# Reordering the start-up RMS-norm pipeline across PE, ACT and DVE, with an early Sqrt activation and a later ACT copy-back in the output phases

A Trainium2 kernel in raw Bass, reviewed for correctness before it was run.

## The reference

~~~python
import math
import jax, jax.numpy as jnp
from jax import lax
import numpy as np
D_MODEL = 1024
BATCH = 1
SEQ = 1024
DEPTH = 1
DEC_BATCH = 1
DEC_SEQ = 32
PAST_LEN = 512
CHUNK = 64
N_HEADS = 16
N_KV_HEADS = 4
HEAD_DIM = 64
GROUP = N_HEADS // N_KV_HEADS
ROT_DIM = HEAD_DIM // 4
ROPE_THETA = 500000.0
WINDOW = 128
WIN_CHUNKS = WINDOW // CHUNK
ATTN_SCALE = HEAD_DIM ** -0.5
LRU_WIDTH = D_MODEL
LRU_BLOCKS = 16
LRU_BLOCK_DIM = LRU_WIDTH // LRU_BLOCKS
LRU_C = 8.0
CONV_W = 4
D_FF = -(-8 * D_MODEL // (3 * 256)) * 256
Q_W = N_HEADS * HEAD_DIM
KV_W = N_KV_HEADS * HEAD_DIM
N_IN = Q_W + 2 * KV_W + 2 * LRU_WIDTH + 2 * D_MODEL
IN_SPLITS = (Q_W, Q_W + KV_W, Q_W + 2 * KV_W, Q_W + 2 * KV_W + LRU_WIDTH, Q_W + 2 * KV_W + 2 * LRU_WIDTH)
RMS_EPS = 1e-6
NEG_INF = -1e30
kernel_name = "hybrid_swa_sink_rglru_streaming_step"
def rms_norm(x, g):
    x32 = x.astype(jnp.float32)
    y = x32 * lax.rsqrt(jnp.mean(x32 * x32, axis=-1, keepdims=True) + RMS_EPS)
    return (y * g.astype(jnp.float32)).astype(x.dtype)
def partial_rope(x, positions):
    freqs = ROPE_THETA ** (-jnp.arange(0, ROT_DIM, 2, dtype=jnp.float32) / ROT_DIM)
    ang = positions.astype(jnp.float32)[:, None] * freqs[None, :]
    cos = jnp.cos(ang)[None, :, None, :]
    sin = jnp.sin(ang)[None, :, None, :]
    xr = x[..., :ROT_DIM].astype(jnp.float32)
    x1, x2 = xr[..., : ROT_DIM // 2], xr[..., ROT_DIM // 2:]
    rot = jnp.concatenate([x1 * cos - x2 * sin, x2 * cos + x1 * sin], axis=-1)
    return jnp.concatenate([rot.astype(x.dtype), x[..., ROT_DIM:]], axis=-1)
def sink_attend(q, k, v, mask, sinks):
    s = jnp.einsum('bnqkgd,bnskd->bnkgqs', q, k).astype(jnp.float32) * ATTN_SCALE
    s = jnp.where(mask[None, :, None, None, :, :], s, NEG_INF)
    sink = sinks.astype(jnp.float32).reshape(N_KV_HEADS, GROUP)[:, :, None, None]
    m = jnp.maximum(jnp.max(s, axis=-1, keepdims=True), sink)
    p = jnp.exp(s - m)
    den = jnp.sum(p, axis=-1, keepdims=True) + jnp.exp(sink - m)
    p = (p / den).astype(v.dtype)
    return jnp.einsum('bnkgqs,bnskd->bnqkgd', p, v)
def shift_chunks(xb, j):
    if j == 0:
        return xb
    return jnp.concatenate([jnp.zeros_like(xb[:, :j]), xb[:, :-j]], axis=1)
def banded_window_attention(q, k, v, sinks):
    B, T = q.shape[:2]
    nc = T // CHUNK
    qb = q.reshape(B, nc, CHUNK, N_KV_HEADS, GROUP, HEAD_DIM)
    kb = k.reshape(B, nc, CHUNK, N_KV_HEADS, HEAD_DIM)
    vb = v.reshape(B, nc, CHUNK, N_KV_HEADS, HEAD_DIM)
    shifts = list(range(WIN_CHUNKS - 1, -1, -1))
    kk = jnp.concatenate([shift_chunks(kb, j) for j in shifts], axis=2)
    vv = jnp.concatenate([shift_chunks(vb, j) for j in shifts], axis=2)
    cidx = jnp.arange(nc)
    mask = jnp.concatenate(
        [jnp.broadcast_to((cidx >= j)[:, None, None], (nc, CHUNK, CHUNK)) for j in shifts], axis=-1)
    o = sink_attend(qb, kk, vv, mask, sinks)
    return o.reshape(B, T, N_HEADS, HEAD_DIM)
def cached_window_attention(q, k, v, k_cache, v_cache, sinks, positions):
    B, T = q.shape[:2]
    kk = jnp.concatenate([k_cache.astype(k.dtype), k], axis=1)
    vv = jnp.concatenate([v_cache.astype(v.dtype), v], axis=1)
    kpos = PAST_LEN - WINDOW + jnp.arange(WINDOW + T)
    qc = positions // CHUNK
    kc = kpos // CHUNK
    mask = (kc[None, :] > qc[:, None] - WIN_CHUNKS) & (kc[None, :] <= qc[:, None])
    o = sink_attend(q.reshape(B, 1, T, N_KV_HEADS, GROUP, HEAD_DIM), kk[:, None], vv[:, None], mask[None], sinks)
    return o.reshape(B, T, N_HEADS, HEAD_DIM), kk[:, -WINDOW:], vv[:, -WINDOW:]
def lin_combine(left, right):
    a1, b1 = left
    a2, b2 = right
    return a1 * a2, a2 * b1 + b2
def rg_lru(xc, h0, w_rg, b_rg, w_ig, b_ig, lru_lambda, stream_start):
    B, T, _ = xc.shape
    xb = xc.reshape(B, T, LRU_BLOCKS, LRU_BLOCK_DIM)
    r = jax.nn.sigmoid((jnp.einsum('btnd,nde->btne', xb, w_rg).reshape(B, T, LRU_WIDTH) + b_rg).astype(jnp.float32))
    i = jax.nn.sigmoid((jnp.einsum('btnd,nde->btne', xb, w_ig).reshape(B, T, LRU_WIDTH) + b_ig).astype(jnp.float32))
    log_a = -LRU_C * r * jax.nn.softplus(-lru_lambda.astype(jnp.float32))
    a = jnp.exp(log_a)
    mult = jnp.sqrt(-jnp.expm1(2.0 * log_a))
    if stream_start:
        mult = mult.at[:, 0].set(1.0)
    b = mult * i * xc.astype(jnp.float32)
    b = b.at[:, 0].add(a[:, 0] * h0.astype(jnp.float32))
    _, h = lax.associative_scan(lin_combine, (a, b), axis=1)
    return h.astype(xc.dtype), h[:, -1].astype(xc.dtype)
def trunk_layer(x, positions, k_cache, v_cache, conv_state, h0, stream_start,
                attn_norm, w_in, q_norm, k_norm, sinks, conv_w, conv_b, w_rg, b_rg, w_ig, b_ig,
                lru_lambda, w_attn_out, w_lru_out, w_o, ffn_norm, w_gate_up, w_down):
    B, T, _ = x.shape
    xn = rms_norm(x, attn_norm)
    z = xn @ w_in
    q, k, v, xl, yg, gl = jnp.split(z, IN_SPLITS, axis=-1)
    q = partial_rope(rms_norm(q.reshape(B, T, N_HEADS, HEAD_DIM), q_norm), positions)
    k = partial_rope(rms_norm(k.reshape(B, T, N_KV_HEADS, HEAD_DIM), k_norm), positions)
    v = v.reshape(B, T, N_KV_HEADS, HEAD_DIM)
    if k_cache is None:
        o = banded_window_attention(q, k, v, sinks)
        k_buf, v_buf = k[:, -WINDOW:], v[:, -WINDOW:]
    else:
        o, k_buf, v_buf = cached_window_attention(q, k, v, k_cache, v_cache, sinks, positions)
    attn_branch = o.reshape(B, T, Q_W) @ w_attn_out
    xp = jnp.concatenate([conv_state.astype(xl.dtype), xl], axis=1)
    xc = conv_b + xp[:, 0:T] * conv_w[0]
    for j in range(1, CONV_W):
        xc = xc + xp[:, j:j + T] * conv_w[j]
    new_conv = xp[:, -(CONV_W - 1):]
    h, h_last = rg_lru(xc, h0, w_rg, b_rg, w_ig, b_ig, lru_lambda, stream_start)
    lru_branch = (h * jax.nn.gelu(yg)) @ w_lru_out
    g_a, g_b = jnp.split(jax.nn.sigmoid(gl), 2, axis=-1)
    x = x + (g_a * attn_branch + g_b * lru_branch) @ w_o
    gate, up = jnp.split(rms_norm(x, ffn_norm) @ w_gate_up, 2, axis=-1)
    x = x + (jax.nn.silu(gate) * up) @ w_down
    return x, k_buf, v_buf, new_conv, h_last
def setup_inputs(seed: int = 0) -> dict:
    key = jax.random.key(seed)
    ks = jax.random.split(key, 26)
    f32 = jnp.float32
    nrm = lambda k, shape, s: jax.random.normal(k, shape, f32) * s
    u = jax.random.uniform(ks[16], (DEPTH, LRU_WIDTH), f32, minval=0.9, maxval=0.999)
    base = u ** (1.0 / LRU_C)
    lru_lambda = jnp.log(base) - jnp.log1p(-base)
    return {
        "x_prompt": nrm(ks[0], (BATCH, SEQ, D_MODEL), 1.0),
        "x_sample": nrm(ks[1], (DEC_BATCH, DEC_SEQ, D_MODEL), 1.0),
        "cache_k": nrm(ks[2], (DEPTH, DEC_BATCH, WINDOW, N_KV_HEADS, HEAD_DIM), 1.0),
        "cache_v": nrm(ks[3], (DEPTH, DEC_BATCH, WINDOW, N_KV_HEADS, HEAD_DIM), 1.0),
        "state_conv": nrm(ks[4], (DEPTH, DEC_BATCH, CONV_W - 1, LRU_WIDTH), 1.0),
        "state_lru": nrm(ks[5], (DEPTH, DEC_BATCH, LRU_WIDTH), 0.5),
        "attn_norm": 1.0 + nrm(ks[6], (DEPTH, D_MODEL), 0.05),
        "w_in": nrm(ks[7], (DEPTH, D_MODEL, N_IN), D_MODEL ** -0.5),
        "q_norm": 1.0 + nrm(ks[8], (DEPTH, HEAD_DIM), 0.05),
        "k_norm": 1.0 + nrm(ks[9], (DEPTH, HEAD_DIM), 0.05),
        "sinks": nrm(ks[10], (DEPTH, N_HEADS), 0.5),
        "conv_w": nrm(ks[11], (DEPTH, CONV_W, LRU_WIDTH), CONV_W ** -0.5),
        "conv_b": nrm(ks[12], (DEPTH, LRU_WIDTH), 0.01),
        "w_rg": nrm(ks[13], (DEPTH, LRU_BLOCKS, LRU_BLOCK_DIM, LRU_BLOCK_DIM), LRU_BLOCK_DIM ** -0.5),
        "b_rg": nrm(ks[14], (DEPTH, LRU_WIDTH), 0.01),
        "w_ig": nrm(ks[15], (DEPTH, LRU_BLOCKS, LRU_BLOCK_DIM, LRU_BLOCK_DIM), LRU_BLOCK_DIM ** -0.5),
        "b_ig": nrm(ks[17], (DEPTH, LRU_WIDTH), 0.01),
        "lru_lambda": lru_lambda,
        "w_attn_out": nrm(ks[18], (DEPTH, Q_W, D_MODEL), Q_W ** -0.5),
        "w_lru_out": nrm(ks[19], (DEPTH, LRU_WIDTH, D_MODEL), LRU_WIDTH ** -0.5),
        "w_o": nrm(ks[20], (DEPTH, D_MODEL, D_MODEL), D_MODEL ** -0.5),
        "ffn_norm": 1.0 + nrm(ks[21], (DEPTH, D_MODEL), 0.05),
        "w_gate_up": nrm(ks[22], (DEPTH, D_MODEL, 2 * D_FF), D_MODEL ** -0.5),
        "w_down": nrm(ks[23], (DEPTH, D_FF, D_MODEL), D_FF ** -0.5),
    }
def reference(x_prompt, x_sample, cache_k, cache_v, state_conv, state_lru,
              attn_norm, w_in, q_norm, k_norm, sinks, conv_w, conv_b, w_rg, b_rg, w_ig, b_ig,
              lru_lambda, w_attn_out, w_lru_out, w_o, ffn_norm, w_gate_up, w_down):
    Bp, Tp, _ = x_prompt.shape
    Bs, Ts, _ = x_sample.shape
    pos_p = jnp.arange(Tp)
    pos_s = PAST_LEN + jnp.arange(Ts)
    conv0 = jnp.zeros((Bp, CONV_W - 1, LRU_WIDTH), x_prompt.dtype)
    h0 = jnp.zeros((Bp, LRU_WIDTH), x_prompt.dtype)
    xp, xs = x_prompt, x_sample
    kp_l, vp_l, cp_l, hp_l = [], [], [], []
    ks_l, vs_l, cs_l, hs_l = [], [], [], []
    for l in range(DEPTH):
        w = (attn_norm[l], w_in[l], q_norm[l], k_norm[l], sinks[l], conv_w[l], conv_b[l], w_rg[l], b_rg[l],
             w_ig[l], b_ig[l], lru_lambda[l], w_attn_out[l], w_lru_out[l], w_o[l], ffn_norm[l],
             w_gate_up[l], w_down[l])
        xp, kb, vb, cb, hb = trunk_layer(xp, pos_p, None, None, conv0, h0, True, *w)
        kp_l.append(kb); vp_l.append(vb); cp_l.append(cb); hp_l.append(hb)
        xs, kb, vb, cb, hb = trunk_layer(xs, pos_s, cache_k[l], cache_v[l], state_conv[l], state_lru[l], False, *w)
        ks_l.append(kb); vs_l.append(vb); cs_l.append(cb); hs_l.append(hb)
    return (xp, xs,
            jnp.stack(kp_l), jnp.stack(vp_l), jnp.stack(cp_l), jnp.stack(hp_l),
            jnp.stack(ks_l), jnp.stack(vs_l), jnp.stack(cs_l), jnp.stack(hs_l))
_drawn_inputs = setup_inputs
def setup_inputs(seed=0):
    import zlib
    import numpy as np
    out = dict(_drawn_inputs(seed))
    spreads = {}
    factors = {'q_norm': 8.0, 'sinks': 64.0, 'b_rg': 23.002, 'b_ig': 8.0}
    for name, (base, spread) in spreads.items():
        noise = np.random.default_rng([zlib.crc32(name.encode()), seed]).standard_normal(out[name].shape)
        drawn = base * np.exp(spread * noise) if base else spread * noise
        out[name] = __import__('jax').numpy.asarray(drawn.astype(out[name].dtype))
    for name, factor in factors.items():
        out[name] = (out[name] * factor).astype(out[name].dtype)
    return out
~~~

## The kernel before

This version passed the check below.

Parts that the change does not touch are left out, as marked.

~~~python
import math
from contextlib import ExitStack
import numpy as np
import concourse.bass as bass
from concourse import mybir
D = 1024
SEQ, DEC = 1024, 32
T = SEQ + DEC
PAST = 512
CHUNK, WINDOW, HD, KVH = 64, 128, 64, 4
ROT, THETA = HD // 4, 500000.0
FF = 2816
EPS = 1e-6
P = 128
KC = D // P
NB = 3
BW = T // NB
CONV = 4
XPW = T + 2 * (CONV - 1)
SX0, SX1 = SEQ + CONV - 1, SEQ + 2 * (CONV - 1)
GROUPS = KVH
FFI = FF // P // 2
UW = 1024
KV_CACHED = CHUNK
KW = SEQ + KV_CACHED + DEC
AU = SEQ // CHUNK + 1
ASLOTS = AU + 3
SIDE_MM = 4 * 3 * KC * NB
START_MM, SLOT_MM, LATE_MM = 66, 11, 6
RING_A = 4
(V_G1, V_G2, V_W0, V_W1, V_W2, V_W3, V_CB, V_BR, V_BI, V_LAM, V_S0, V_S1, V_S2, V_H0, V_SP, V_NSP) = range(16)
NV_IN, NV = 14, 16
C_ID, C_ONE, C_BLK, C_PERM, C_VEC = 0, P, 2 * P, 3 * P, 4 * P
C_GAIN = C_VEC + KC * NV_IN
C_SINK = C_GAIN + 2
C_END = C_SINK + D // P
HT = 32
# ... lines 38 to 78 left out
L_FRONT = 6
FRONT_UNITS = (0, 1, 2, 4, 3, 5)
V_FIRST = 4
JOBS_L = 4 * NB + 4 * NB
KG_DMAS, VG_DMAS = 16 * 4, 16 * 5
PAIR_ROWS = ROT // 2
TURNED = (13, 14, 17, 20, 23)
V_PAIR = 12
A_UNIT, B_UNIT, Q_UNIT = (46, 47, 50, 53, 56, 59, 62, 65), 38, (36, 48, 54, 60)
EARLY = [(8 * _g - 2 if _g else 0) + u for _g in range(GROUPS) for u in FRONT_UNITS] + [30, 31, 34, 35, 36, 37]
SIDE_UNIT = len(EARLY)
# ... lines 90 to 92 left out
EARLY_N = len(EARLY)
WLO_UNITS, WAO_UNITS = (12, 20, 28, 32), (51, 57, 63, 66)
WO_UNIT, FF_UNIT = 68, 68 + KC
HALF = T // 2
QB = HALF // 2
KQ = 4
SLOTS = 4
PRODUCTS = 7
F_TILES = FF // P
LRU_OUT, ATTN_OUT, OUT, GATE_UP, DOWN = 0, 1, 2, 3, 4
DOWN_ROWS = (4, 4, 3)
PHASES = DOWN + len(DOWN_ROWS)
PAIRS = (KC // 2, KC // 2, KC // 2, F_TILES) + (KC // 2,) * len(DOWN_ROWS)
PHASE_FIRST = tuple(sum(PAIRS[:t]) for t in range(PHASES + 1))
N_PAIRS = PHASE_FIRST[PHASES]
PLAIN = PHASE_FIRST[GATE_UP]
PLAIN_ORDER = ((0, 0, 0), (0, 0, 1), (0, 1, 1), (0, 1, 0), (1, 0, 1), (1, 1, 1), (1, 0, 0), (1, 1, 0))
PLAIN_BANKS = {(0, 0): 2, (1, 1): 0, (0, 1): 4, (1, 0): 6}
FP32 = ((0, 1, 2, 3, 4, 5, 6), (2, 3, 4, 5, 6), (2, 3, 4, 5, 6), (0, 2, 3, 4, 5, 6)) + ((2, 3, 4, 5, 6),) * 3
X_FIRST = tuple(f + (f == PLAIN) for f in PHASE_FIRST[:PHASES])
BANKS = ((0, 1), (4, 5), (2, 3), (6, 7), (0, 1), (4, 5), (6, 7))
LOWS = ((0, 1, 2, 3, 4, 5, 6),) * 3 + ((1, 0, 2, 3, 4, 5, 6),) + ((0, 1, 2, 3, 4, 5, 6),) * 3
HIGHS = ((0, 1, 2, 4, 5, 3, 6), (0, 1, 4, 5, 2, 3, 6), (0, 1, 2, 5, 4, 3, 6), (1, 0, 5, 2, 3, 4, 6)) + ((0, 1, 4, 5, 2, 3, 6),) * 3
MERGED_LRU = 3 * PAIRS[LRU_OUT]
X_LOADED = {ATTN_OUT: 32, DOWN: 64, DOWN + 1: 96, DOWN + 2: 128}
def phase_of(p):
    return max(t for t in range(PHASES) if PHASE_FIRST[t] <= p)
def by_rows(t):
    return t in (LRU_OUT, ATTN_OUT) or t >= DOWN
def chunks_of(t):
    return DOWN_ROWS[t - DOWN] if t >= DOWN else KQ
def products_of(p):
    return len(PLAIN_ORDER) if p == PLAIN else PRODUCTS
def in_fp32(p, r):
    t = phase_of(p)
    return p == PLAIN or p == X_FIRST[t] and r in FP32[t]
SPLIT = [(p, r) for p in range(N_PAIRS) for r in range(products_of(p)) if not in_fp32(p, r)]
SPLIT_AT = {pr: i for i, pr in enumerate(SPLIT)}
ENDED = [sum(2 * products_of(q) for q in range(p)) for p in range(N_PAIRS + 1)]
SPLITS = [sum(q < p for q, _ in SPLIT) for p in range(N_PAIRS + 1)]
# ... lines 133 to 140 left out
def two_loads(t):
    return t in (LRU_OUT, ATTN_OUT, PHASES - 1)
def loads(p):
    return 16 * sum(1 + two_loads(phase_of(q)) for q in range(p % 2, p + 1, 2))
def res_loads(p):
    def bufs(q):
        t = phase_of(q)
        return {LRU_OUT: (q % 2,), ATTN_OUT: (0, 1), OUT: (int(q == PHASE_FIRST[OUT] + 1),), GATE_UP: ()}.get(t, ((q - PHASE_FIRST[DOWN]) % 2,))
    return {b: 16 * sum(b in bufs(q) for q in range(p + 1)) for b in bufs(p)}
def w_high_after():
    at = {(0, 3): SPLIT[:SLOTS]}
    for s in range(SLOTS, len(SPLIT)):
        p, r = SPLIT[s - SLOTS]
        made, k = SPLIT[s]
        first = made - 1
        if first in X_FIRST[1:]:
            if k in (1, 2, 3):
                p, r = first, k + 2
            elif k == 0 and first == X_FIRST[GATE_UP]:
                p, r = first, 0
        at.setdefault((p, r), []).append(SPLIT[s])
# ... lines 162 to 169 left out
def x_high_after():
    at = {(0, 0): [(LRU_OUT, 2)], (0, 1): [(LRU_OUT, 4), (LRU_OUT, 5)], (0, 2): [(LRU_OUT, 3)], (0, 4): [(LRU_OUT, 6)]}
    for t in range(1, PHASES):
        f = X_FIRST[t]
        if t == GATE_UP:
            order = {(f, 0): (5, 2), (f, 1): (3,), (f, 2): (4,), (f, 4): (6,)}
# ... lines 176 to 185 left out
def build(nc, small_in, x_in, cs_in, w_in, kc_in, vc_in, y_out, kp_out, vp_out, ks_out, vs_out, tail_out):
    f32, f32r = mybir.dt.float32, mybir.dt.float32r
    ALU, ACT, AX = mybir.AluOpType, mybir.ActivationFunctionType, mybir.AxisListType
    kt_dram = nc.dram_tensor("kt_scratch", [KVH * HD, KW], f32, kind="Internal").ap()
    v_dram = nc.dram_tensor("v_scratch", [T, KVH * HD], f32, kind="Internal").ap()
    mb_dram = nc.dram_tensor("mb_scratch", [KC, P, T], f32, kind="Internal").ap()
    ta_dram = nc.dram_tensor("ta_scratch", [KC, P, T], f32, kind="Internal").ap()
    tb_dram = nc.dram_tensor("tb_scratch", [KC, P, T], f32, kind="Internal").ap()
    o_dram = nc.dram_tensor("o_scratch", [KC, P, T], f32, kind="Internal").ap()
    x1_dram = nc.dram_tensor("x1_scratch", [KC, P, T], f32, kind="Internal").ap()
    h_dram = nc.dram_tensor("h_scratch", [F_TILES, P, T], f32, kind="Internal").ap()
# ... lines 197 to 201 left out
    with ctx:
        def tensor(stack, name, shape, dt=f32):
            return stack.enter_context(nc.sbuf_tensor(name, shape, dt))
        def sem(name):
            return ctx.enter_context(nc.semaphore(name))
# ... lines 207 to 226 left out
        with ExitStack() as s:
            xsq = tensor(s, "xsq", [P, NB, KC, BW])
            xstd = tensor(s, "xstd", [P, NB, BW])
            x32 = tensor(s, "x32", [P, 4, BW])
            spt = tensor(s, "spt", [P, 6, KC])
            xsum = tensor(s, "xsum", [P, 4, BW])
            wg = tensor(s, "wg", [P, 2, UW])
        with ExitStack() as s:
# ... lines 235 to 288 left out
        bank = [ctx.enter_context(nc.psum_tensor(f"bank{i}", [P, 512], f32)) for i in range(8)]
# ... lines 290 to 338 left out
        vec_done, sp_act = sem("vectors_done"), sem("softplus_exp")
        xsq_done, xchunk_done, xss_done, xstd_done, xrec_done = sem("x_squared"), sem("x_chunk_sums"), sem("x_sumsq"), sem("x_std"), sem("x_rstd")
        xrow_done, x32_done, xh_done, xlp_done = sem("x_rstd_copied"), sem("x_normed"), sem("x_high"), sem("x_low")
        zero_done = sem("sums_zeroed")
# ... lines 343 to 388 left out
        def _(pool):
# ... lines 390 to 393 left out
            def split(i, u, first, turned=False):
# ... lines 395 to 397 left out
                for half in range(2):
                    c = slice(half * UW // 2, (half + 1) * UW // 2)
                    if i < V_PAIR and i % 3 == 2:
                        c = slice(half * P, (half + 1) * P)
                    raw, high, low = wraw[:, u, c], wh[:, u, c], wl[:, u, c]
                    if turned:
                        raw, high, low = turn(raw), straight(high), straight(low)
                    nc.gpsimd.tensor_scalar(high, raw, 1.0, 0.0, ALU.mult, ALU.add).then_inc(split_done, 1)
                    wait(pool, split_done, 8 * i + 4 * u + 2 * half - 7)
                    nc.gpsimd.tensor_tensor(low, raw, high.bitcast(f32), ALU.subtract).then_inc(split_done, 1)
            def x_low(n):
                for c in range(KC):
# ... lines 410 to 472 left out
            for p in range(N_PAIRS):
# ... lines 474 to 476 left out
                for r in range(PRODUCTS):
                    late = p == X_FIRST[t] + 1 and r == 1
                    if r in (0, 1, 2) and not late:
                        w_sum(p, r)
# ... lines 481 to 487 left out
        def _(pe):
# ... lines 489 to 495 left out
                mm(out, lhs[0], rhs[1][cols], start=False, stop=False)
                return mm(out, lhs[1], rhs[0][cols], start=False, stop=last)
            def dense_block(slot, n, rh, rl, each=None):
                job = plan.take(last=n == NB - 1)
                wait(pe, free[job.bank], job.before)
                out = bank[job.bank][:, 0:BW]
                for k in range(KC):
                    if n == 0 and k % 4 == 0:
                        weights(0, k // 4)
                    w = slice(k * P, (k + 1) * P)
                    for lhs, rhs in ((wh, rh), (wh, rl), (wl, rh)):
                        i = mm(out, lhs[:, slot, w], rhs[:, k, blk(n)], start=k == 0 and rhs is rh and lhs is wh,
                               stop=k == KC - 1 and lhs is wl)
                        if k == KC - 1 and lhs is wl:
                            i.then_inc(job.done[0], 1)
                        if each:
                            each()
                return job
            def dense(slot, rh, rl, each=None):
                for n in range(NB):
                    dense_block(slot, n, rh, rl, each)
            pe.wait_ge(small_in_s, 32)
            def sumsq(n):
                if n == 2:
                    pe.wait_ge(x32_done, KC)
                parts = (0, 1) if n == 0 else (n + 1,)
                for j in parts:
                    pe.wait_ge(xchunk_done, j + 1)
                    i = mm((aux0, aux1)[n % 2][:, 0:BW], ones, xsum[:, j, :], start=j == parts[0], stop=j == parts[-1])
                i.then_inc(xss_done, 1)
            def raw_block(u, n):
                job = plan.take(last=n == NB - 1)
                pe.wait_ge(wg01_done[u], KC)
                for k in range(KC):
                    if k == 0:
                        pe.wait_ge(x_in_s[n], 16)
                    elif k == KC // 2 and n == 0:
                        pe.wait_ge(x_half_s, 16)
                    i = mm(bank[job.bank][:, 0:BW], wg[:, u, k * P:(k + 1) * P], acc[:, k, blk(n)], start=k == 0, stop=k == KC - 1)
                i.then_inc(job.done[0], 1)
            def lru_front(g, first):
                if first:
                    raw_block(0, 0)
                    sumsq(0)
                    raw_block(0, 1)
                    sumsq(1)
                    raw_block(0, 2)
                    raw_block(1, 0)
                    sumsq(2)
                    raw_block(1, 1)
                    raw_block(1, 2)
                else:
                    for i in range(2):
                        dense(i, acth, actl)
                for i in range(2):
                    for n in range(NB):
                        if first and i == 0:
                            pe.wait_ge(xlp_done, KC * (n + 1))
                        dense_block(i, n, acth, actl)
                for i in range(2):
                    wait(pe, xcl_done, 2 * g + i + 1)
                    for gate in range(2):
                        weights(0, gate)
                        for n in range(NB):
                            job = plan.take(last=gate == 1 and n == NB - 1)
                            wait(pe, free[job.bank], job.before)
                            out, w = bank[job.bank][:, 0:BW], slice(gate * P, (gate + 1) * P)
                            mm(out, wh[:, i, w], xch[:, i, blk(n)], start=True, stop=False)
                            mm(out, wh[:, i, w], xcl[:, i, blk(n)], start=False, stop=False)
                            mm(out, wl[:, i, w], xch[:, i, blk(n)], start=False, stop=True).then_inc(job.done[0], 1)
            lru_front(0, True)
            for g in range(1, GROUPS):
                lru_front(g, False)
            def values(t, job, k):
                out, c0 = bank[job.bank][:, 0:KVH * HD], min(t * P, T - P)
                w, x = slice(k % 4 * 256, k % 4 * 256 + 256), slice(c0, c0 + P)
                mm(out, acth[:, k, x], wh[:, k // 4, w], start=k == 0, stop=False)
                mm(out, acth[:, k, x], wl[:, k // 4, w], start=False, stop=False)
                return mm(out, actl[:, k, x], wh[:, k // 4, w], start=False, stop=k == KC - 1)
            vjobs = [plan.take() for t in range(V_FIRST)]
            for half in range(4):
                weights(half // 2, half % 2)
                for job in vjobs:
                    if half == 0:
                        wait(pe, free[job.bank], job.before)
                    for k in (2 * half, 2 * half + 1):
                        i = values(vjobs.index(job), job, k)
                    if half == 3:
                        i.then_inc(job.done[0], 1)
            for t in range(V_FIRST, 9):
                if t == 8:
                    plan.units.add()
# ... lines 588 to 704 left out
            def pair(p):
                t = phase_of(p)
                for r in range(PRODUCTS):
# ... lines 708 to 711 left out
                    else:
                        pe.wait_ge(wlo_done, SPLIT_AT[p, r] + 1)
                        if p == X_FIRST[t] + (r in FP32[t]):
                            low_done(t, r)
                    for n in range(2):
# ... lines 717 to 758 left out
                        for k in range(KQ):
                            i = mm(out, w_quarter(p, m, kh)[:, k, :], acc[:, KQ * kh + k, piece(h, n)],
                                   start=kh == 0 and k == 0, stop=kh == 1 and k == KQ - 1, skip_group_check=True)
                        i.then_inc(mm_done, 1)
            for b in range(RING_A):
                pe.wait_ge(free[b], plan.uses[b].value())
            pe.wait_ge(exp_done, AU * GROUPS)
            pe.wait_ge(pt_done, AU * GROUPS)
            pe.wait_ge(ot_done, AU * GROUPS)
            for p in range(N_PAIRS):
                if p == PLAIN:
                    plain_pair(p)
                else:
                    pair(p)
        @block.scalar
        def _(act):
            plan = Plan(job_done, unit_done)
            f = nc.scalar.activation
            act.wait_ge(small_in_s, 32)
            f(spt[:, 0, :], vec_in[:, :, V_LAM], ACT.Abs).then_inc(sp_act, 1)
            act.wait_ge(sp_act, 1)
            f(spt[:, 1, :], spt[:, 0, :], ACT.Exp, scale=-1.0).then_inc(sp_act, 1)
            def squares(n):
                act.wait_ge(x_in_s[n], 16)
                for half in range(2):
                    if n == 0 and half == 1:
                        act.wait_ge(x_half_s, 16)
                    cs4 = slice(4 * half, 4 * half + 4)
                    f(xsq[:, n, cs4, :], acc[:, cs4, blk(n)], ACT.Square).then_inc(xsq_done, 1)
            def root(n):
                act.wait_ge(xss_done, n + 1)
                f(xstd[:, n, :], (aux0, aux1)[n % 2][:, 0:BW], ACT.Sqrt, scale=1.0 / D, bias=EPS).then_inc(xstd_done, 1)
            def high(n, chunks):
                for c in chunks:
                    act.wait_ge(x32_done, n * KC + c + 1)
                    f(acth[:, c, blk(n)], x32[:, c % 4, :], ACT.Copy).then_inc(xh_done, 1)
            def rstd_row(n):
                act.wait_ge(xrec_done, n + 1)
                f((aux0, aux1)[n % 2][:, 0:BW], xstd[:, n, :], ACT.Copy).then_inc(xrow_done, 1)
            act.wait_ge(vec_done, 1)
            act.wait_ge(raw_loaded[0], 16)
            for c in range(KC):
                f(wg[:, 0, c * P:(c + 1) * P], wraw[:, 0, c * P:(c + 1) * P], ACT.Identity, scale=vt[:, c, V_G1:V_G1 + 1])\
                    .then_inc(wg01_done[0], 1)
            squares(0)
            squares(1)
            root(0)
            squares(2)
            rstd_row(0)
            root(1)
            high(0, range(KC))
            rstd_row(1)
            high(1, range(0, 4))
            root(2)
            high(1, range(4, KC))
            rstd_row(2)
            high(2, range(KC))
            def lru_front(g, first):
                for i, n in [(i, n) for i in range(2) for n in range(NB)]:
                    job = plan.take(last=n == NB - 1)
                    if first:
                        continue
                    if n == 0:
                        wait(act, msq_done, 2 * g + i - 1)
                    wait(act, *job.done)
                    ps, c0 = bank[job.bank], CONV - 1 + n * BW
                    if n < NB - 1:
                        f(xp[:, i, c0:c0 + BW], ps[:, 0:BW], ACT.Copy).then_inc(free[job.bank], 1)
                    else:
                        f(xp[:, i, c0:SX0], ps[:, 0:BW - DEC], ACT.Copy)
                        f(xp[:, i, SX1:XPW], ps[:, BW - DEC:BW], ACT.Copy).then_inc(free[job.bank], 1)
                def conv_high(i):
                    wait(act, conv_done, 16 * g + 8 * i + 8)
                    f(xch[:, i, :], xc[:, i, :], ACT.Copy).then_inc(xch_done, 1)
                conv_high(0)
                wait(act, vg_done, g + 1)
                for i in range(2):
                    if not first:
                        wait(act, prod_done, 2 * g + i - 1)
                    for n in range(NB):
                        job = plan.take(last=n == NB - 1)
                        wait(act, *job.done)
                        f(gel[:, i, blk(n)], bank[job.bank][:, 0:BW], ACT.Gelu_apprx_tanh).then_inc(free[job.bank], 1)
                    if i == 0:
                        conv_high(1)
                for i in range(2):
                    wait(act, tail_done, 6 * g + 2 * i + 2)
                    for gate in range(2):
                        for n in range(NB):
                            job = plan.take(last=gate == 1 and n == NB - 1)
                            wait(act, *job.done)
                            dst = (xp, ti)[gate][:, i, blk(n)]
                            f(dst, bank[job.bank][:, 0:BW], ACT.Tanh, scale=0.5,
                              bias=vg[:, i, V_BR + gate:V_BR + gate + 1]).then_inc(free[job.bank], 1)
                for i in range(2):
                    if i == 0:
# ... lines 855 to 862 left out
                for i in range(2):
                    wait(act, msq_done, 2 * g + i + 1)
                    f(xc[:, i, :], xc[:, i, :], ACT.Sqrt).then_inc(mult_done, 1)
            lru_front(0, True)
            for g in range(1, GROUPS):
# ... lines 868 to 905 left out
            def k_root(k):
                wait(act, ss_done, k + 1)
                wait(act, rope_done, k - 1)
                f(qstd[:, k % 2, :], aux0[:, 0:BW], ACT.Sqrt, scale=1.0 / HD, bias=EPS).then_inc(std_done, 1)
            def q_root(g):
                for j, (rows, units) in enumerate(((slice(0, P), slice(0, AU - 1)), (slice(0, 2 * DEC), slice(AU - 1, AU)))):
                    wait(act, qss_done, g + 1)
                    wait(act, qinv_done, 4 * g)
                    f(qroot[rows, units, :], aux0[rows, 2 * units.start:2 * units.stop].rearrange("p (u h) -> p u h", h=2),
                      ACT.Sqrt, scale=1.0, bias=HD * EPS).then_inc(qroot_done, 1)
            def store_k(k):
                act.wait_ge(rope_done, k + 1)
# ... lines 918 to 1061 left out
            def splits_done(t):
                act.wait_ge(xlo_done, nth_low(t, LOWS[t][-1]))
                act.wait_ge(mm_done, ended(X_FIRST[t], PRODUCTS - 1))
            def copy_back(p):
                t = phase_of(p)
                if t == ATTN_OUT:
                    act.wait_ge(merged, MERGED_LRU + 4)
                else:
# ... lines 1070 to 1084 left out
            def evict(p, r):
                t, fp = phase_of(p), p - PLAIN
                if r == 0:
                    par = fp % 2 if t == GATE_UP else 0
                    for n in range(2):
# ... lines 1090 to 1094 left out
                        elif t == LRU_OUT and p:
                            act.wait_ge(merged, 3 * p)
                        elif t in (ATTN_OUT, OUT):
                            act.wait_ge(merged, MERGED_LRU + min(4 * (p - PHASE_FIRST[ATTN_OUT]), 4 * PAIRS[ATTN_OUT]))
                        f(u2(par, n), bank[BANKS[0][n]][:, 0:QB], ACT.Copy, scale=0.5 if t == OUT else 1.0)\
                            .then_inc(s1_done, 1)
# ... lines 1101 to 1107 left out
                        f(gate(0, n), bank[BANKS[4][n]][:, 0:QB], ACT.Silu).then_inc(c11_done, 1)
                if t == GATE_UP and r == 5:
                    for n in range(2):
                        act.wait_ge(c12_done, 2 * nth(p) + n + 1)
                        f(gate(1, n), gate(1, n), ACT.Silu).then_inc(silu_done, 1)
            def scale_weights():
                act.wait_ge(praw_in[PLAIN % 2], loads(PLAIN))
                w = praw[PLAIN % 2][:, :].rearrange("p (m c n) -> p m c n", m=2, n=P)
                for c in range(KC):
                    f(w[:, :, c, :], w[:, :, c, :], ACT.Identity, scale=vt[:, c, V_G2:V_G2 + 1]).then_inc(wg_done, 1)
            def plain_evict():
                for h in range(2):
                    for n in range(2):
                        act.wait_ge(ssall_done, 2 * h + n + 1)
                        f(ssum[:, piece(h, n)], bank[6 + n][:, 0:QB], ACT.Sqrt, scale=1.0 / D, bias=EPS).then_inc(std2_done, 1)
                for h in (1, 0):
                    for n in range(2):
                        act.wait_ge(plain_done, (5, 1)[h] + n)
                        f(gate(h, n), gate(h, n), ACT.Silu).then_inc(plain_silu, 1)
                    if h:
                        x_high(GATE_UP, 1)
                        x_high(GATE_UP, 0)
            w_after, x_after = w_high_after(), x_high_after()
            act.wait_ge(unit_done, EARLY_N)
            x_high(LRU_OUT, 0)
            x_high(LRU_OUT, 1)
            act.wait_ge(ot_done, AU * GROUPS)
            for i in range(2):
                act.wait_ge(ot_stored[i], 32)
            for i in range(NB):
                act.wait_ge(t_stored[i], 16 * 2 * KC)
            for p in range(N_PAIRS):
                if p == PLAIN:
                    plain_evict()
                    continue
                for r in range(PRODUCTS):
                    ready = [made for made in w_after.get((p, r), ()) if made == (p, r + SLOTS) and r == 0]
                    for made in ready:
                        w_high(*made)
                    evict(p, r)
                    for made in w_after.get((p, r), ()):
                        if made not in ready:
                            w_high(*made)
                    for made in x_after.get((p, r), ()):
                        x_high(*made)
                    if r == 0 and p - 1 in (X_FIRST[ATTN_OUT], X_FIRST[OUT]):
                        copy_back(p - 1)
                    if p == PLAIN - 1 and r == 3:
                        scale_weights()
        @block.vector
        def _(dve):
            plan = Plan(job_done, unit_done)
            V = nc.vector
            stt = V.scalar_tensor_tensor
            steps = [0]
            def vec(ins):
                ins.then_inc(vec_done, 1)
                steps[0] += 1
                dve.wait_ge(vec_done, steps[0])
            dve.wait_ge(small_in_s, 32)
            vec(V.tensor_copy(vt[:, :, 0:NV_IN], vec_in))
            vec(V.tensor_scalar(vt[:, :, V_BR:V_BI + 1], vec_in[:, :, V_BR:V_BI + 1], 0.5, None, ALU.mult))
            vec(V.tensor_scalar(nsink[:, :], sink, -1.0, None, ALU.mult))
            dve.wait_ge(sp_act, 2)
            e1, s1, s2, q1 = spt[:, 1, :], spt[:, 2, :], spt[:, 3, :], spt[:, 4, :]
            vec(V.tensor_scalar(s2, e1, 2.0, None, ALU.add))
            vec(V.reciprocal(q1, s2))
            vec(V.tensor_tensor(s1, e1, q1, ALU.mult))
            vec(V.tensor_tensor(s2, s1, s1, ALU.mult))
            vec(V.tensor_scalar(q1, s2, 1.0 / 15, None, ALU.mult))
            for n in (13, 11, 9, 7, 5, 3):
                vec(stt(q1, q1, 1.0 / n, s2, ALU.add, ALU.mult))
            vec(stt(q1, q1, 1.0, s1, ALU.add, ALU.mult))
            vec(V.tensor_scalar(s1, vec_in[:, :, V_LAM], -1.0, 0.0, ALU.mult, ALU.max))
            vec(stt(s1, q1, 2.0, s1, ALU.mult, ALU.add))
            vec(V.tensor_scalar(vt[:, :, V_SP], s1, 4.0, None, ALU.mult))
            vec(V.tensor_scalar(vt[:, :, V_NSP], s1, -4.0, None, ALU.mult))
            def chunk_sum(n, c0, c1, j):
                dve.wait_ge(xsq_done, 2 * n + (c1 + 3) // 4)
                k = (c1 - c0) // 2
                while k > 1:
                    half = xsq[:, n, c0:c0 + k, :]
                    vec(V.tensor_tensor(half, half, xsq[:, n, c0 + k:c0 + 2 * k, :], ALU.add))
                    k //= 2
                V.tensor_tensor(xsum[:, j, :], xsq[:, n, c0, :], xsq[:, n, c0 + 1, :], ALU.add).then_inc(xchunk_done, 1)
            def rstd(n):
                dve.wait_ge(xstd_done, n + 1)
                V.reciprocal(xstd[:, n, :], xstd[:, n, :]).then_inc(xrec_done, 1)
            def norm(n, chunks):
                dve.wait_ge(xrow_done, n + 1)
                for c in chunks:
                    i = n * KC + c
                    if i >= 4:
                        dve.wait_ge(xlp_done, i - 3)
                    stt(x32[:, c % 4, :], acc[:, c, blk(n)], vt[:, c, V_G1:V_G1 + 1], (aux0, aux1)[n % 2][:, 0:BW],
                        ALU.mult, ALU.mult).then_inc(x32_done, 1)
            def scale_raw(u, n, job):
                wait(dve, *job.done)
                dve.wait_ge(xrec_done, n + 1)
                ps, c0 = bank[job.bank], CONV - 1 + n * BW
                if n < NB - 1:
                    V.tensor_tensor(xp[:, u, c0:c0 + BW], ps[:, 0:BW], xstd[:, n, :], ALU.mult).then_inc(free[job.bank], 1)
                else:
                    V.tensor_tensor(xp[:, u, c0:SX0], ps[:, 0:BW - DEC], xstd[:, n, 0:BW - DEC], ALU.mult)
                    V.tensor_tensor(xp[:, u, SX1:XPW], ps[:, BW - DEC:BW], xstd[:, n, BW - DEC:BW], ALU.mult)\
                        .then_inc(free[job.bank], 1)
            raw_jobs = [[plan.take(last=n == NB - 1) for n in range(NB)] for u in range(2)]
            chunk_sum(0, 0, KC // 2, 0)
            chunk_sum(0, KC // 2, KC, 1)
            dve.wait_ge(raw_loaded[1], 16)
            for c in range(KC):
                V.tensor_scalar(wg[:, 1, c * P:(c + 1) * P], wraw[:, 1, c * P:(c + 1) * P], vt[:, c, V_G1:V_G1 + 1], None, ALU.mult)\
                    .then_inc(wg01_done[1], 1)
            chunk_sum(1, 0, KC, 2)
            rstd(0)
            norm(0, range(0, 4))
            rstd(1)
            norm(0, range(4, KC))
            chunk_sum(2, 0, KC, 3)
            norm(1, range(0, 4))
            rstd(2)
            norm(1, range(4, KC))
            for n in range(NB):
                scale_raw(0, n, raw_jobs[0][n])
            norm(2, range(KC))
            for n in range(NB):
                scale_raw(1, n, raw_jobs[1][n])
            def skip(jobs, per_unit=NB):
                for n in range(jobs):
                    plan.take(last=n % per_unit == per_unit - 1)
            def streams(i, j, src):
                return ((src[:, i, 0:SEQ], xp[:, i, j:j + SEQ]),
                        (src[:, i, SEQ:T], xp[:, i, SX0 + j:SX0 + j + DEC]))
            def lru_front(g, first):
                wait(dve, tau_done, 2 * g)
                V.tensor_copy(vg[:, :, :], vt[:, bass.ds(2 * g, 2), :]).then_inc(vg_done, 1)
                wait(dve, vg_done, g + 1)
                for i in range(2):
                    if not first:
                        wait(dve, msq_done, 2 * g + i - 1)
                    V.memset(xp[:, i, 0:CONV - 1], 0.0).then_inc(pad_done, 1)
                    V.tensor_copy(xp[:, i, SX0:SX1], vg[:, i, V_S0:V_S2 + 1]).then_inc(pad_done, 1)
                for i, n in [(i, n) for i in range(2) for n in range(NB)]:
                    jobs[i] = raw_jobs[i][n] if first else plan.take(last=n == NB - 1)
                for i in range(2):
                    wait(dve, free[jobs[i].bank], jobs[i].after)
                    wait(dve, pad_done, 4 * g + 2 * i + 2)
                    if not first:
                        wait(dve, prod_done, 2 * g + i - 1)
                    c0 = 16 * g + 8 * i
                    for j in range(CONV):
                        w = vg[:, i, V_W0 + j:V_W0 + j + 1]
                        for s, (dst, src) in enumerate(streams(i, j, xc)):
                            if j == 0:
                                V.tensor_scalar(dst, src, w, vg[:, i, V_CB:V_CB + 1], ALU.mult, ALU.add).then_inc(conv_done, 1)
                            else:
                                wait(dve, conv_done, c0 + 2 * j - 1 + s)
                                stt(dst, src, w, dst, ALU.mult, ALU.add).then_inc(conv_done, 1)
                    c = 2 * g + i
                    wait(dve, xch_done, c + 1)
                    V.tensor_tensor(xcl[:, i, :], xc[:, i, :], xch[:, i, :].bitcast(f32), ALU.subtract).then_inc(xcl_done, 1)
                    V.tensor_copy(tail[:, c, 0:3], xp[:, i, SEQ:SX0]).then_inc(tail_done, 1)
                    V.tensor_copy(tail[:, c, 3:6], xp[:, i, XPW - 3:XPW]).then_inc(tail_done, 1)
                skip(2 * NB)
# ... lines 1272 to 1404 left out
            def used(t, k):
                low_done(t, k)
                if k in FP32[t]:
                    dve.wait_ge(mm_done, ended(X_FIRST[t], k))
            def x_sum(t, i):
                q = [[quarter(t, r, c) for c in range(2)] for r in range(2)]
# ... lines 1411 to 1479 left out
            def x_unused(t):
                low_done(t, LOWS[t][-1])
                dve.wait_ge(mm_done, ended(X_FIRST[t], PRODUCTS - 1))
            def first_sums(p, scale, nres):
                par = (p - PLAIN) % 2 if phase_of(p) == GATE_UP else 0
# ... lines 1485 to 1495 left out
            def combine_gated(p, r):
# ... lines 1497 to 1520 left out
                if r != 4:
                    row_in(p, b)
                    src = flat((u4(0), None, u4(0), u2(0))[r - 3])
                    stt(half, half, 1.0, src, ALU.add, ALU.mult).then_inc((merged, gated_done)[t], 1)
                if t == ATTN_OUT:
                    i = p - PHASE_FIRST[t]
                    dve.wait_ge(gated_done, 3 * i + (1, 1, 2, 3)[r - 3])
# ... lines 1528 to 1532 left out
            def combine_added(p, r):
# ... lines 1534 to 1547 left out
                for n in range(2):
# ... lines 1549 to 1551 left out
                    a = res[b][:, m, piece(h, n)]
                    if p == X_FIRST[OUT] + 1 and r == 3:
                        x_unused(t)
                    dst = acc[:, 2 * i + m, piece(h, n)] if t == OUT and p != X_FIRST[OUT] else a
                    stt(dst, bank[BANKS[r][n]][:, 0:QB], scale, a, ALU.mult, ALU.add).then_inc(done, 1)
                if t == OUT and r >= 4:
# ... lines 1558 to 1591 left out
            for p in range(N_PAIRS):
# ... lines 1593 to 1595 left out
                t = phase_of(p)
                first = p == X_FIRST[t]
                nxt = t + 1 if p + 1 == PHASE_FIRST[t + 1] and t + 1 not in (GATE_UP, PHASES) else None
                if p == PHASE_FIRST[OUT] + 2:
# ... lines 1600 to 1605 left out
                if nxt:
                    x_sum(nxt, 0)
                    part_low(nxt, 0)
                second = p == X_FIRST[t] + 1
                if first and t == LRU_OUT:
                    part_low(t, 0)
# ... lines 1612 to 1615 left out
                elif second:
                    part_low(t, 6 if t in (ATTN_OUT, OUT) else 5)
                combine(p, 2)
                if nxt:
                    part_low(nxt, 1)
                if first:
                    if t == LRU_OUT:
                        part_low(t, 2)
                    x_sum(t, 3)
                elif second and t not in (ATTN_OUT, OUT):
                    part_low(t, 6)
                combine(p, 3)
# ... lines 1628 to 1631 left out
                combine(p, 4)
                if first and t in (ATTN_OUT, OUT):
                    part_low(t, 4)
                combine(p, 5)
# ... lines 1636 to 1639 left out
                if first:
                    part_low(t, 5 if t in (ATTN_OUT, OUT) else 4)
                combine(p, 6)
                if nxt == OUT:
                    x_sum(nxt, 2)
        @block.sync
        def _(sp):
# ... lines 1647 to 1713 left out
            def x_unused(t):
                sp.wait_ge(xlo_done, nth_low(t, LOWS[t][-1]))
                sp.wait_ge(mm_done, ended(X_FIRST[t], PRODUCTS - 1))
            def load_x(t):
                x_unused(t - 1)
                if t == ATTN_OUT:
                    i0, n, src = 0, KC // 2, o_dram
                    for i in range(2):
# ... lines 1722 to 1732 left out
            def at_lru_out(p):
# ... lines 1734 to 1742 left out
                store_mb(p - 1)
                if p + 1 < PHASE_FIRST[ATTN_OUT]:
                    sp.wait_ge(mb_stored[(p - 1) % 2], 16)
                    load_res((p + 1) % 2, tiles(tb_dram, p + 1))
# ... lines 1747 to 1750 left out
            def at_attn_out(p):
                i = p - PHASE_FIRST[ATTN_OUT]
                if i == 0:
                    sp.wait_ge(mb_stored[0], 32)
# ... lines 1755 to 1771 left out
            def at_out(p):
                i = p - PHASE_FIRST[OUT]
                if i == 0:
                    sp.wait_ge(merged, MERGED_LRU + 4 * PAIRS[ATTN_OUT])
                    for b in range(2):
                        load_res(b, x_in[:, 2 * b:2 * b + 2, :])
# ... lines 1778 to 1810 left out
            for p in range(N_PAIRS):
# ... lines 1812 to 1820 left out
                if p == 1:
                    load_x(ATTN_OUT)
                if fp == 12:
                    load_x(DOWN)
# ... lines 1825 to 1894 left out
def rope_tables():
# ... lines 1896 to 1899 left out
    cos[:ROT], sin[:ROT] = np.tile(np.cos(ang), (2, 1)), np.tile(np.sin(ang), (2, 1))
    return np.stack([np.tile(cos, (2, 1)), np.tile(sin, (2, 1))], 1)
# ... lines 1902 to 1910 left out
def kernel(**inputs):
# ... lines 1912 to 1917 left out
    sinks = np.tile(np.repeat(a["sinks"][0].reshape(GROUPS, 2, 2).transpose(1, 0, 2).reshape(2, 8), HT, 0), (2, 1))
    gains = np.stack([np.tile(a["q_norm"][0], 2), np.tile(a["k_norm"][0], 2)], 1)
# ... lines 1920 to 1931 left out
    args = [nc.dram_tensor(f"in_{k}", v.shape, mybir.dt.float32, kind="ExternalInput").ap() for k, v in arrays.items()]
    args += [nc.dram_tensor(f"out_{k}", s, mybir.dt.float32, kind="ExternalOutput").ap() for k, s in outs.items()]
# ... lines 1934 to 1943 left out
~~~

## The change

The change shortens the start-up chain that computes the input RMS norm. PE runs the third raw block before the second sum of squares. DVE starts the block-1 sum as soon as half of its squares exist and takes the block-2 sum earlier, and ACT makes the first four high parts before the second root. A small Sqrt on the softplus scratch brings the Sqrt activation table in before the first root needs it. In the output phases the copy-back of the first pair moves one product later, so that it does not hold up ACT's other work.

~~~diff
--- before.py
+++ after.py
@@ -537,10 +537,10 @@
                 if first:
                     raw_block(0, 0)
                     sumsq(0)
                     raw_block(0, 1)
+                    raw_block(0, 2)
                     sumsq(1)
-                    raw_block(0, 2)
                     raw_block(1, 0)
                     sumsq(2)
                     raw_block(1, 1)
                     raw_block(1, 2)
@@ -800,14 +800,16 @@
             for c in range(KC):
                 f(wg[:, 0, c * P:(c + 1) * P], wraw[:, 0, c * P:(c + 1) * P], ACT.Identity, scale=vt[:, c, V_G1:V_G1 + 1])\
                     .then_inc(wg01_done[0], 1)
             squares(0)
+            f(spt[:, 0, :], spt[:, 1, :], ACT.Sqrt)
             squares(1)
             root(0)
             squares(2)
             rstd_row(0)
+            high(0, range(0, 4))
             root(1)
-            high(0, range(KC))
+            high(0, range(4, KC))
             rstd_row(1)
             high(1, range(0, 4))
             root(2)
             high(1, range(4, KC))
@@ -1149,9 +1151,9 @@
                         if made not in ready:
                             w_high(*made)
                     for made in x_after.get((p, r), ()):
                         x_high(*made)
-                    if r == 0 and p - 1 in (X_FIRST[ATTN_OUT], X_FIRST[OUT]):
+                    if r == 1 and p - 1 in (X_FIRST[ATTN_OUT], X_FIRST[OUT]):
                         copy_back(p - 1)
                     if p == PLAIN - 1 and r == 3:
                         scale_weights()
         @block.vector
@@ -1217,14 +1219,20 @@
             dve.wait_ge(raw_loaded[1], 16)
             for c in range(KC):
                 V.tensor_scalar(wg[:, 1, c * P:(c + 1) * P], wraw[:, 1, c * P:(c + 1) * P], vt[:, c, V_G1:V_G1 + 1], None, ALU.mult)\
                     .then_inc(wg01_done[1], 1)
-            chunk_sum(1, 0, KC, 2)
+            q = xsq[:, 1, :, :]
+            dve.wait_ge(xsq_done, 3)
+            vec(V.tensor_tensor(q[:, 0:2, :], q[:, 0:2, :], q[:, 2:4, :], ALU.add))
             rstd(0)
+            dve.wait_ge(xsq_done, 4)
+            vec(V.tensor_tensor(q[:, 4:6, :], q[:, 4:6, :], q[:, 6:8, :], ALU.add))
+            vec(V.tensor_tensor(q[:, 0:2, :], q[:, 0:2, :], q[:, 4:6, :], ALU.add))
+            V.tensor_tensor(xsum[:, 2, :], q[:, 0, :], q[:, 1, :], ALU.add).then_inc(xchunk_done, 1)
             norm(0, range(0, 4))
+            chunk_sum(2, 0, KC, 3)
+            norm(0, range(4, KC))
             rstd(1)
-            norm(0, range(4, KC))
-            chunk_sum(2, 0, KC, 3)
             norm(1, range(0, 4))
             rstd(2)
             norm(1, range(4, KC))
             for n in range(NB):
~~~

## The check

The check is the build for the chip, then a run in the instruction-level simulator with its race detector on. The run must end, and the outputs must be finite and agree with the reference within bounds. The ways it can end:

A. it passes
B. a data race: two accesses to the same memory (SBUF, PSUM or DRAM) that nothing orders, a PSUM bank conflict among them
C. a semaphore race: a wait that different increments can meet, or an increment or clear that is not ordered with a wait and can change what the wait sees
D. deadlock or hang: instructions wait on each other for ever, whether the build finds the cycle, the simulator stops, or the run times out
E. NaN or inf turns up in an output or on the way
F. wrong values: finite, but they differ from the reference by more than the check allows
G. a read of memory that was never written or still holds another tile's data, or an access out of bounds
H. the build refuses the kernel: no space, an operand or instruction that the hardware rules do not allow, or a check of the builder such as low-precision accumulation
I. the chip stops the program with an error

## The review, before the run

**Start-up order (deadlock).** The new order was walked through with counts.
- DVE waits `xsq_done` 3, then `rstd(0)` waits `xstd_done` 1. ACT's `root(0)` needs `xss_done` 1, which PE's `sumsq(0)` gives after `xchunk_done` 2. Both chunk sums precede this on DVE.
- `norm(0, range(0, 4))` needs `xrow_done` 1. ACT gives it after `squares(2)`, which needs only a DMA.
- `high(0, range(0, 4))` needs `x32_done` 1 to 4. `root(1)` needs `sumsq(1)`, hence `xchunk_done` 3, which DVE signals before `norm(0, ...)`.
- `norm(0, range(4, KC))` waits `xlp_done` 1 to 4, fed by the first four highs. `rstd(1)` waits `xstd_done` 2, and `root(1)` now precedes the second half of the highs.
- `sumsq(2)` waits `x32_done` 8 and `xchunk_done` 4, and both come earlier on DVE than `rstd(2)`.

No cycle appears. Moving `raw_block(0, 2)` ahead adds only a wait on `x_in_s[2]`. The `plan.take` order is unchanged, so banks and jobs still match DVE's `raw_jobs`.

**Block-1 sum.** `q[0:2]+=q[2:4]`, `q[4:6]+=q[6:8]`, `q[0:2]+=q[4:6]`, then `q0+q1` adds all eight chunks once. At `xsq_done` 3 only chunks 0 to 3 are touched while ACT may still write 4 to 7. Every dependent step goes through `vec`. One more `vec_done` increment is counted by `steps[0]`, and the visible ACT wait is only for 1. `xchunk_done` still rises in the order 0, 1, 2, 3.

**PSUM aux banks.** `aux0` is rewritten by `sumsq(2)` only after `x32_done` 8, when `norm(0)` has finished reading it. `aux1` goes PE, ACT root, ACT row, DVE norm, each step behind a semaphore.

**x32 ring.** `norm` still waits `xlp_done` `i - 3`. The order of `x32_done` and `xh_done` is unchanged.

**copy_back at r == 1.** For ATTN_OUT, `evict(p, 0)` already waits `merged` at `MERGED_LRU + 4`, the same value `copy_back` needs. For OUT, the second pair uses residual buffer 1, so its combine does not need the copy out of buffer 0. ACT work before the new place needs products 0 and 1 of pair p, which do not need the copy. Part of the body is not shown, so some doubt remains.

**The added Sqrt (least trust).** `f(spt[:, 0, :], spt[:, 1, :], ACT.Sqrt)` reads `spt[:, 1, :]`, written earlier on ACT by the Exp that raises `sp_act` to 2.
- ACT waits only for `sp_act` 1, which covers the Abs.
- Between Exp and Sqrt its waits are `vec_done` 1, `raw_loaded[0]`, `x_in_s[0]` and `x_half_s`.
- `vec_done` 1 is DVE's first copy, issued before DVE's `dve.wait_ge(sp_act, 2)`. The others are load semaphores. None follows completion of the Exp.

So this same-engine read after write has no semaphore edge. The shown code gives every other such pair an edge:
- `act.wait_ge(sp_act, 1)` between Abs and Exp;
- `vec` on DVE;
- the `split_done` wait on Pool;
- `conv_done` across one intervening instruction;
- `dve.wait_ge(xrec_done, n + 1)` in `scale_raw`, long after the reciprocal.

The Trainium skill's "VectorE: DVE Perf Modes" page says program order does not make such a read safe. It also says one intervening operation removed the staleness on DVE. Here ten ACT instructions and DMA waits intervene, so values should be right. A detector that orders accesses only through semaphores would still report the pair. One that accepts engine order or elapsed time would not.

The Sqrt's write to `spt[:, 0, :]` has no increment. Later ACT increments cover it, as with the uncounted half of the `xp` copies. DVE never reads that row. The input is exp of a non-positive number, so no NaN arises.

Chances: A 0.35, B 0.53, C 0.02, D 0.04, E 0.01, F 0.02, G 0.01, H 0.02, I 0.00.

Forecast: B

## The result

The version failed with a data race.

~~~text
RaceCondition: Single-core race (core 0)
READ(spt) without proper synchronization with prior op WRITE(spt) which is Activation instruction #2, but this READ is only synchronized with Activation instructions through #1.
Prior Instruction I-13891 : ACT Activation wait:S[softplus_exp]>=1 out=[dt.float32@spt_set+8:[[48, 128], [1, 8]]] in=[dt.float32@spt_set:[[48, 128], [1, 8]], 0, -1, 0] func=ActivationFunctionType.Exp  update:S[softplus_exp]++1
Current Instruction I-13906 : ACT Activation out=[dt.float32@spt_set:[[48, 128], [1, 8]]] in=[dt.float32@spt_set+8:[[48, 128], [1, 8]], 0, 1, 0] func=ActivationFunctionType.Sqrt 
~~~

## The repair

A later version passed the same check. Against the failing version:

~~~diff
--- before.py
+++ after.py
@@ -795,19 +795,19 @@
             def rstd_row(n):
                 act.wait_ge(xrec_done, n + 1)
                 f((aux0, aux1)[n % 2][:, 0:BW], xstd[:, n, :], ACT.Copy).then_inc(xrow_done, 1)
             act.wait_ge(vec_done, 1)
             act.wait_ge(raw_loaded[0], 16)
             for c in range(KC):
                 f(wg[:, 0, c * P:(c + 1) * P], wraw[:, 0, c * P:(c + 1) * P], ACT.Identity, scale=vt[:, c, V_G1:V_G1 + 1])\
                     .then_inc(wg01_done[0], 1)
             squares(0)
-            f(spt[:, 0, :], spt[:, 1, :], ACT.Sqrt)
+            f(qstd[:, 0, 0:KC], ones[:, 0:KC], ACT.Sqrt)
             squares(1)
             root(0)
             squares(2)
             rstd_row(0)
             high(0, range(0, 4))
             root(1)
             high(0, range(4, KC))
             rstd_row(1)
             high(1, range(0, 4))
~~~

## Why

**The fault.** The added line `f(spt[:, 0, :], spt[:, 1, :], ACT.Sqrt)` reads a row that an earlier instruction of the same engine wrote, and no wait stands between the two.

The order on ACT is as follows.
1. `f(spt[:, 0, :], vec_in[:, :, V_LAM], ACT.Abs).then_inc(sp_act, 1)` is Activation instruction #1.
2. `act.wait_ge(sp_act, 1)` proves that #1 has completed.
3. `f(spt[:, 1, :], spt[:, 0, :], ACT.Exp, scale=-1.0).then_inc(sp_act, 1)` is Activation instruction #2. It takes `sp_act` to 2.
4. ACT then waits for `vec_done` 1 and `raw_loaded[0]`, makes eight `wg` chunks with Identity, and runs `squares(0)`, with its waits on `x_in_s[0]` and `x_half_s` and its two Square instructions.
5. The new Sqrt reads `spt[:, 1, :]`.

Nowhere in steps 4 and 5 does ACT wait for `sp_act` 2. The `vec_done` wait does not carry that fact. DVE issues three `vec` steps before `dve.wait_ge(sp_act, 2)`, so `vec_done` 1, 2 and 3 are all reached without the Exp. Only a value of 4 or more would have implied it. The remaining waits of step 4 did not supply the edge either, since the tool counts the read as synchronized only through #1.

The message matches this count. The prior write is the Exp, which waits for `softplus_exp` at 1 and raises it by 1. The current read is the Sqrt, printed with no wait and no increment, and "this READ is only synchronized with Activation instructions through #1". Ten Activation instructions lie between the two, and the detector gives no credit for them or for engine order.

Before the change, the shown lines have no later ACT read of `spt`. DVE is the consumer of `spt[:, 1, :]`, and it has `dve.wait_ge(sp_act, 2)`. The new line added a consumer on ACT without adding the wait.

**The repair.** It replaces that one line with `f(qstd[:, 0, 0:KC], ones[:, 0:KC], ACT.Sqrt)`.
- The input is now `ones`, which PE already uses in `sumsq` after `small_in_s` 32. ACT waits for `small_in_s` 32 before its first activation, so the read needs no further edge if `ones` is part of that load, as PE's use and `C_ONE` suggest; its definition is not shown.
- The output is now a corner of `qstd`. In the shown lines its writer is `k_root`, which overwrites the slot much later, after a wait on `ss_done`.
- The Sqrt no longer touches `spt`, neither the row the Exp wrote nor the row it read.

This cures the fault, because the unordered pair no longer exists. The result of the Sqrt is not used by any shown line in either version, so changing its operand costs nothing.

The diff touches nothing else. The new order of `raw_block(0, 2)` and `sumsq(1)`, the split block-1 sum on DVE, the moved `high`, `rstd` and `chunk_sum` calls, and `copy_back` at `r == 1` all remain in the version that passed. They have nothing to do with the failure.

Another repair would be `act.wait_ge(sp_act, 2)` in front of the old Sqrt (not run).

**Not settled.** The Sqrt also wrote `spt[:, 0, :]`, which the Exp had read. The run stopped at the read, so it does not show whether that second pair would have been reported.

## On a chip

Harm is unlikely: the Sqrt's result goes to `spt[:, 0, :]`, which no shown line reads afterwards, and ten ACT instructions separate it from the Exp. The Trainium skill's page "VectorE: DVE Perf Modes" does report stale same-engine reads between consecutive instructions, but also that one intervening operation removed them on DVE. For ScalarE at this distance nothing shown measures it, so this rests on the code and on that page by analogy.

## The review in hindsight

The review was right, and the deciding step was to list each ACT wait between the Exp and the Sqrt and ask what it proves: "None follows completion of the Exp." Setting `vec_done` 1 against DVE's own order, "issued before DVE's `dve.wait_ge(sp_act, 2)`", closed the only indirect path through DVE. The tool's "only synchronized with Activation instructions through #1" is the same statement.

The review left open whether the detector accepts engine order, and kept 0.35 on a pass. The code leaned one way: `act.wait_ge(sp_act, 1)` stands between two adjacent ACT instructions, as the review itself noted. Its walk through the reordered start-up and the moved `copy_back` found no fault, and the repaired version passed with all of that unchanged.

## What to carry to other kernels

When an instruction is added only for a side effect, such as bringing in an activation table early, its operands still count as real reads and writes. For each one, find the earlier accesses it conflicts with (the producer of a read, the earlier readers and writers of a written place) and a wait or an explicit drain that implies their completion, even when both run on the same engine (PE apart) and many instructions lie between. When both run on the same engine, a wait on another engine's counter helps only if the value waited for is reached after that engine has itself waited for the producer, directly or through other waits. Good candidates for the operands of such an instruction are a constant already covered by an earlier wait and an output that nothing else is using yet; check also that later users of that output's bytes are ordered after this write.
